# A change to a kernel

A Trainium2 kernel in raw Bass. Each change is traced through the code before it is run; then its result is given, and at the end why.

## The inputs

From the reference program:

~~~python
D_MODEL = 1024
BATCH = 1
SEQ = 1024
DEPTH = 1
N_META = 16
GRID_W = 64
HEAD_DIM = 64
N_Q_HEADS = 8
N_KV_HEADS = 2
GQA_GROUP = N_Q_HEADS // N_KV_HEADS
ATTN_WIDTH = N_Q_HEADS * HEAD_DIM
KV_WIDTH = N_KV_HEADS * HEAD_DIM
FOURIER_GROUPS = 8
FOURIER_GROUP_DIM = 64
FOURIER_WIDTH = FOURIER_GROUPS * FOURIER_GROUP_DIM
MIX_WIDTH = FOURIER_WIDTH + ATTN_WIDTH
IN_WIDTH = 2 * FOURIER_WIDTH + ATTN_WIDTH + 2 * KV_WIDTH + ATTN_WIDTH
SPLIT_POINTS = (FOURIER_WIDTH, 2 * FOURIER_WIDTH, 2 * FOURIER_WIDTH + ATTN_WIDTH,
                2 * FOURIER_WIDTH + ATTN_WIDTH + KV_WIDTH,
                2 * FOURIER_WIDTH + ATTN_WIDTH + 2 * KV_WIDTH)
Q_BLOCK = 128
ROPE_THETA = 10000.0
AXIS_ROT_DIM = HEAD_DIM // 2
AXIS_N_FREQ = AXIS_ROT_DIM // 2
EPS = 1e-6
ATT_HEADS = 8
ATT_WIDTH = ATT_HEADS * HEAD_DIM
CONV_GROUPS = 8
CONV_WIDTH = D_MODEL - ATT_WIDTH
CONV_K = 3
FFN_CONV_K = 3
D_FF = 2816
RMS_EPS = 1e-6
_drawn_inputs = setup_inputs
def setup_inputs(seed=0):
    out = dict(first_inputs(seed))
    for name, value in second_inputs(seed + 1).items():
        if name != "x":
            out[name + "_2"] = value
    return out
def setup_inputs(seed=0):
    import zlib
    import numpy as np
    out = dict(_drawn_inputs(seed))
    spreads = {}
    factors = {'b_fmix': 4.271, 'q_norm_g': 8.0, 'k_norm_g': 8.0}
    for name, (base, spread) in spreads.items():
        noise = np.random.default_rng([zlib.crc32(name.encode()), seed]).standard_normal(out[name].shape)
        drawn = base * np.exp(spread * noise) if base else spread * noise
        out[name] = __import__('jax').numpy.asarray(drawn.astype(out[name].dtype))
    for name, factor in factors.items():
        out[name] = (out[name] * factor).astype(out[name].dtype)
    return out
~~~

## The kernel

This version passes the check below. Parts that the changes do not touch are left out, as marked.

~~~python
from contextlib import ExitStack
import concourse.bass as bass
import numpy as np
from concourse import mybir
F32 = mybir.dt.float32
F32R = mybir.dt.float32r
ALU = mybir.AluOpType
ACT = mybir.ActivationFunctionType
AX = mybir.AxisListType.X
P = 128
D = 1024
KT = D // P
N_TOK = 1024
TT = N_TOK // P
META = 16
# ... lines 16 to 19 left out
KV_HEADS = 2
GROUP = HEADS // KV_HEADS
FW = 512
# ... lines 23 to 27 left out
SLOT = 4 * HALF
# ... lines 29 to 31 left out
KTILES = 9
FF = 2816
FT = FF // P
PAIR = 2 * P
# ... lines 36 to 38 left out
META_VLO = 32
META_LO = 64
META_ROWS = 80
# ... lines 42 to 45 left out
A_GATE_PAIRS = (2, 3, 2, 3)
# ... lines 47 to 64 left out
C_Q = C_FGATE + 4
C_AGATE = C_Q + 4
C_OUT = C_AGATE + 4
# ... lines 68 to 85 left out
U_AGATE = 4
# ... lines 87 to 152 left out
def tm_signals():
# ... lines 154 to 156 left out
    groups += [(KTILES, C_KV + 2), (TT, C_Q + 4), (TT, C_OUT + 4), (TT, C_OUT + 8), (TT, C_V2 + 4),
               (TT, C_OUT2 + 4), (TT, C_OUT2 + 8)]
    out, count = [], 0
    for units, used in groups:
        for u in range(units):
            if used is not None and u == units - 1:
                out.append(("w_used", used))
            else:
                count += 1
                out.append(("tm_mm", count))
    return out
SEMS = """
x_in0 x_in1 x_in2 x_in3 x_in4 x_in5 x_in6 x_in7 x_in8
# ... lines 170 to 176 stand in the diff
causal_in causal_set st_a st_v z_mm z_l z_e z_w wt_mm wt_hi wt_lo av2_mm at_hi at_out ones_set vr_set vh_hi vh_set
mix_half mix_a mix_v cv_pad cv_y cv_st at_st0 at_st1 g_st0 g_st1 ct_in ct_hi ct_done as_in as_hi as_done
gl_in0 gl_in1 gl_sig br_mm mg_free mg_t mr_hi mr_done
gains2_in xr_in0 xr_in1 x2_out x2_stored
dn_mm up_half up_c up_s up_g up_f dn_hi dn_lo dn_ya dn_yv gains3_in xf_in0 xf_in1 f_out f_stored
""".split()
def two_block_kernel(nc, a, const, scratch, out):
    ctx = ExitStack()
    with ctx:
        S = {name: ctx.enter_context(nc.semaphore(name)) for name in SEMS}
        TM = tm_signals()
        base = (nc.sbuf_base + 63) // 64 * 64
        def at(name, shape, first, dt=F32):
            size = int(np.prod(shape[1:]))
            assert first + size <= TOP, (name, first + size, TOP)
            return nc.alloc_sbuf_tensor_at(name, shape, dt, offset=base + 4 * first)
        TOP = (nc.sbuf_top - base) // 4
        WS = at("w_staging", [P, 2, SLOT], 0)
        WR = at("w_ring", [P, 4, 2, SLOT], 2 * SLOT, F32R)
        c0 = 10 * SLOT
        IDENT = at("ident", [P, P], c0)
        VEC = at("vectors", [P, 3, VROWS], c0 + 128)
        SS = at("sumsq", [P, 16], c0 + 288)
        LN = at("ln", [P, 16], c0 + 304)
        YY = at("rsqrt_guess", [P, 16], c0 + 320)
        MM = at("mean", [P, 16], c0 + 336)
        YA = at("newton_a", [P, 16], c0 + 352)
        YB = at("newton_b", [P, 16], c0 + 368)
        RSTD = at("rstd", [P, 16], c0 + 384)
        RX = at("rstd_x", [P, 16], c0 + 400)
        ZERO = at("zero", [P, 8], c0 + 688)
        NB = at("minus_max", [P, 2], c0 + 424)
# ... lines 209 to 213 left out
        R1 = A0
# ... lines 215 to 229 left out
        DE = at("dft", [P, 2, 2, 4, HALF], R1, F32R)
# ... lines 231 to 238 left out
        CHA = at("channel_a", [P, 2, HALF], R1 + 4160)
        FT1 = at("f_out", [P, 4, N_TOK], R2 + 15824)
        A1 = at("u", [P, 2, KT, POS], R1, F32R)
# ... lines 242 to 246 left out
        GE = at("gate_e", [P, 2, N_TOK], R2 + 3584)
        KV = at("k_v", [P, KTILES, PAIR], R2 + 5632)
        QS = at("q_stack", [P, HEADS, N_TOK], R2, F32R)
        KHH = at("k_hi_hi", [P, KV_HEADS, KEYS], R2 + 8192, F32R)
        KLL = at("k_lo_lo", [P, KV_HEADS, KEYS], R2 + 10280, F32R)
        VV = at("v_hi_ones_lo", [P, KTILES, KV_HEADS, 3 * DH], R2 + 12368, F32R)
        T0 = R2 + 15824
        YN = at("normed", [P, FW], T0)
        YC = at("times_cos", [P, FW], T0 + 512)
        YS = at("times_sin", [P, FW], T0 + 1024)
        SQ = at("square", [P, 2, FW], T0 + 4144)
        RQ = at("rotated", [P, 2, FW], T0 + 5168)
        GE2 = at("gate_e2", [P, 2, N_TOK], T0 + 2088)
        PR = at("probs", [P, 2, KEYS], T0)
# ... lines 261 to 267 stand in the diff
        H = at("h", [P, TT, D], R2)
        XR = at("x_again", [P, 2, FW], R2 + 13312)
        GF = at("final_gain", [P, D], R2 + 14336)
        JUNK = at("junk", [P, D], R2 + 15360)
        A2 = at("h2", [P, 2, KT, N_TOK], R1, F32R)
        B = R1 + 16384
        QS2 = [at(f"q2_stack{i}", [P, N_TOK], B + 1024 * i, F32R) for i in range(2)]
        KHH2 = [at(f"k2_hi_hi{i}", [P, N_TOK], B + 2048 + 1024 * i, F32R) for i in range(2)]
        KLL2 = [at(f"k2_lo_lo{i}", [P, N_TOK], B + 4096 + 1024 * i, F32R) for i in range(2)]
        ZL = at("softplus_part", [P, 2, N_TOK], B + 6144)
        ZS = at("softplus", [P, 3, N_TOK], B + 8192)
        WT = at("stick_w_t", [P, 2, TT, 2 * P], B + 11264, F32R)
        VH = at("v2_split", [P, TT, 2, 2, DH], B + 15360, F32R)
        VR = at("v2", [P, TT, FW], B + 17408)
        AT = at("att_out", [P, 2, PAIR], B + 21504)
        GT = at("gate_out", [P, 2, FW], B + 22016)
# ... lines 284 to 290 stand in the diff
        ATC = (at("att_hi", [P, 4, N_TOK], B + 8192, F32R), at("att_lo", [P, 4, N_TOK], B + 17408, F32R))
        GLD = at("merge_gates", [P, 2, 2, N_TOK], B + 12288)
        MT = at("merged", [P, 2, N_TOK], c1)
        MR = at("merged_split", [P, 2, KT, N_TOK], R1, F32R)
# ... lines 295 to 299 left out
        UB = at("up_buf", [P, 2, N_TOK], c1)
        A4 = at("ffn_in", [P, 2, KT, N_TOK], R1, F32R)
        FFT = at("ffn_mid", [P, FT, N_TOK], TOP - FT * N_TOK)
        FS = at("ffn_split", [P, 2, 2, N_TOK], R1, F32R)[:, :, :, 0:FW]
        Y2 = at("ffn_out", [P, 4, D], R1 + 4096)
        XF = at("x2_again", [P, 2, D], R1 + 8192)
        GL = at("last_gain", [P, D], R1 + 10240)
        JUNK3 = at("junk3", [P, D], R1 + 11264)
        PB = ctx.enter_context(nc.psum_tensor("psum", [P, 8, 512], F32))
# ... lines 309 to 314 left out
        def turned_k(u):
            return PB[0:DH, u % 2, 0:PAIR].rearrange("p (g n) -> p g n", n=P)
        def slot(c):
            return WR[:, c % 4, 0, :], WR[:, c % 4, 1, :]
        def plain(r):
            return r.bitcast(F32)
        def tokens_of(u):
            return (META + P * u, P) if u < TT else (0, META)
# ... lines 323 to 327 left out
        def down_ready(eng, half, t):
            if t < 3:
                eng.wait_ge(S["dn_mm"], 3 * half + t + 1)
            else:
                eng.wait_ge(S["w_used"], C_DOWN + FT * (half + 1))
# ... lines 333 to 343 left out
        def mix_ready(eng, u, h):
            if h:
                eng.wait_ge(S["w_used"], C_MIX + u + 1)
# ... lines 347 to 356 left out
        scratch = dict(scratch)
        for name, shape in (("gates", (2, D, N_TOK)), ("att", (512, N_TOK)), ("conv", (512, N_TOK))):
            scratch[name] = nc.dram_tensor(f"scratch_{name}", shape, F32, kind="Internal").ap()
# ... lines 360 to 378 left out
        def _(sp):
# ... lines 380 to 384 left out
            for n, c in enumerate(ORDER):
                if c == 2:
                    small_loads(sp)
                if c == C_BR:
# ... lines 389 to 392 left out
                    for f in range(3):
                        sp.dma_start(ATR[:, f, :], scratch["att"][P * f:P * f + P, :]).then_inc(S["as_in"], 16)
                if c == C_BR + 1:
                    sp.wait_ge(S["z_mm"], STEPS)
                    sp.wait_ge(S["cv_st"], 64)
                    for f in range(4):
                        sp.dma_start(CTR[:, f, :], scratch["conv"][P * f:P * f + P, :]).then_inc(S["ct_in"], 16)
                if n >= 2:
                    sp.wait_ge(S["w_split"], n - 1)
# ... lines 402 to 406 left out
                for first, src in parts:
                    size = int(np.prod(src.shape[1:]))
                    dst = WS[:, n % 2, first:first + size]
                    if len(src.shape) == 3:
                        dst = dst.rearrange("p (k n) -> p k n", k=src.shape[1])
                    sp.dma_start(dst, src).then_inc(S[f"w_staged{n % 2}"], 16)
            with sp.Fori(1, FT) as j:
                for s in range(2):
                    sp.wait_ge(S["w_split"], j * 2 + (C_UP + s - 1))
# ... lines 416 to 418 left out
            for half in range(2):
                with sp.Fori(0, FT // 2) as j:
                    for s in range(2):
                        sp.wait_ge(S["w_split"], j * 2 + (C_DOWN + FT * half + s - 1))
# ... lines 423 to 425 left out
        def _(pool):
            def split(c, s, hi, lo, width, staged, free):
                pool.wait_ge(S[f"w_staged{s}"], staged)
                if free is not None:
                    pool.wait_ge(S["w_used"], free)
                w = width - 8
                pool.tensor_tensor(hi[:, w:width], WS[:, s, w:width], ZERO[:, :], ALU.add)
                pool.tensor_scalar(hi[:, 0:w], WS[:, s, 0:w], 1.0, 0.0, ALU.mult, ALU.add).then_inc(S["w_hi"], 1)
# ... lines 434 to 441 stand in the diff
                staged[c % 2] += 16 * len(w_dram[c][1])
                split(c, c % 2, *slot(c), w_dram[c][0], staged[c % 2], c - 3 if c >= 4 else None)
            pool.wait_ge(S["nt_mm"], N_A1 + KTILES)
            pool.memset(plain(VV[:, TT, :, :]), 0.0).then_inc(S["vv_set"], 1)
            pool.memset(plain(VV[:, 0:TT, :, DH:2 * DH]), 1.0).then_inc(S["vv_set"], 1)
            pool.wait_ge(S["vv_set"], 2)
            pool.memset(plain(VV[0:META, TT, :, DH:2 * DH]), 1.0).then_inc(S["vv_set"], 1)
            pool.memset(plain(VV[META_LO:META_LO + META, TT, :, DH:2 * DH]), 1.0).then_inc(S["vv_set"], 1)
            pool.wait_ge(S["vv_set"], 4)
            def run(c_from, c_to, parts):
                whole = (c_to - c_from) // 4 * 4
                if whole:
                    with pool.Fori(0, whole // 4) as i:
                        for k in range(4):
                            c = c_from + k
                            split(i * 4 + c, c % 2, *slot(c), WCH,
                                  i * (32 * parts) + (staged[c % 2] + 16 * parts * (k // 2 + 1)), i * 4 + (c - 3))
                    for x in range(2):
                        staged[x] += 8 * parts * whole
# ... lines 461 to 467 stand in the diff
                pool.wait_ge(S["o_bank"], p + 1)
                pool.wait_ge(S[f"ag_in{b % 2}"], 16 * (b // 2 + 1))
                pool.tensor_tensor(OT[row, buf, :], OT[row, buf, :], AG[row, b % 2, PAIR * (p % 2):PAIR * (p % 2) + PAIR],
                                   ALU.mult).then_inc(S["o_out"], 1)
            def gated_lo(p):
                row, col, buf = pair_place(p)
# ... lines 474 to 481 stand in the diff
                pool.wait_ge(S["pt_hi"], 3 * i + 3)
                if i >= 7:
# ... lines 484 to 492 stand in the diff
                    gated_lo((i - 9) // 2)
            gated(PAIRS - 3)
            gated_lo(PAIRS - 4)
            gated(PAIRS - 2)
# ... lines 497 to 500 left out
            run(C_OUT + 4, C_BR, 1)
            run(C_BR, C_OUT2, 2)
# ... lines 503 to 511 left out
            run(C_UP + 4, C_END, 1)
        @block.tensor
        def _(pe):
            n_nt, n_tm, n_fm = 0, 0, 0
            def settle(nt=0, tm=0, fm=0):
                for name, count in (("nt_free", nt), ("tm_free", tm), ("fm_free", fm)):
                    if count:
                        pe.wait_ge(S[name], count)
            def three(dst, sh, sl, mh, ml, first, last):
                pe.matmul(dst, sh, mh, start=first, stop=False)
                pe.matmul(dst, sh, ml, start=False, stop=False)
                return pe.matmul(dst, sl, mh, start=False, stop=last)
# ... lines 524 to 531 left out
            def tm_units(t0, units, c0, chunks, ncols, stat, before=None, after=None, follows=False, lead=1):
                def part(u, j):
# ... lines 534 to 539 left out
                    if u == 0:
                        pe.wait_ge(S["w_split"], turn_of(c0 + j) + 1)
# ... lines 542 to 547 left out
                    if u == units - 1:
                        ins.then_inc(S["w_used"], 1)
                    elif j == chunks - 1:
# ... lines 551 to 568 left out
            def fm_unit(c, mov, banks, between=None, halves=range(2)):
                pe.wait_ge(S["w_split"], c + 1)
                sh, sl = slot(c)
                for h in halves:
                    for k in range(KT):
                        mh, ml = mov(k, h)
                        ins = three(PB[:, 2 * banks + h, :], sh[:, P * k:P * k + P], sl[:, P * k:P * k + P],
# ... lines 576 to 581 stand in the diff
            for t in range(KTILES):
                transpose_tile(N_U + t, N_U, N_U, tokens_of(t)[1])
            pe.wait_ge(S["vec_in"], 48)
            for i in range(3):
                ins = pe.transpose(PB[:, 7, VROWS * i:VROWS * (i + 1)], VROW[:, i, :], IDENT[0:VROWS, 0:VROWS])
# ... lines 587 to 602 left out
            for h in range(2):
                for kind in range(2):
                    c = C_DFT + 2 * h + kind
                    pe.wait_ge(S["w_split"], c + 1)
                    mh, ml = slot(c)
                    for ct in range(4):
# ... lines 609 to 615 left out
                        ins.then_inc(S["w_used"] if ct == 3 else S["tm_mm"], 1)
# ... lines 617 to 629 left out
            def kv_unit(u):
# ... lines 631 to 634 left out
                for j in range(2):
                    if u == 0:
                        pe.wait_ge(S["w_split"], C_KV + j + 1)
# ... lines 638 to 642 left out
                    if u == KTILES - 1:
                        ins.then_inc(S["w_used"], 1)
                    elif j:
                        ins.then_inc(S["tm_mm"], 1)
            def turn_k(u):
# ... lines 648 to 653 left out
                ins.then_inc(S["pr_t"], 1)
            def turn_q(u):
# ... lines 656 to 660 left out
                else:
                    pe.wait_ge(S["fm_free"], U_FGATE + 4)
# ... lines 663 to 665 left out
                ins.then_inc(S["pr_t"], 1)
# ... lines 667 to 703 left out
            def turn_probs(i):
                pe.wait_ge(S["sc_exp"], 3 * i + 3)
                for g in range(3):
                    if i:
                        pe.wait_ge(S["pt_lo"], 3 * (i - 1) + g + 1)
# ... lines 709 to 713 left out
            def attend(p, part):
                g = p // 4 // GROUP
                if part == 0:
                    pe.wait_ge(S["pt_lo"], 6 * (p + 1))
                    if p >= 2:
                        pe.wait_ge(S["o_bank"], p - 1)
                dst = PB[:, 6 + p % 2, 0:PAIR]
# ... lines 721 to 723 left out
                    pe.wait_ge(S["pt_meta"], 2 * p + 2)
                for kt in (range(5), range(5, TT))[part]:
                    ph, pl = (PT[:, x, kt, PAIR * (p % 2):PAIR * (p % 2) + PAIR] for x in range(2))
                    pe.matmul(dst, VV[:, kt, g, 0:P], ph, start=kt == 0, stop=False)
# ... lines 728 to 734 stand in the diff
            scores(0)
            settle(fm=U_AGATE + 2)
            fm_unit(C_AGATE + 3, a1_half, A_GATE_PAIRS[3], halves=range(1))
            scores(1)
            settle(fm=U_AGATE + 3)
            turn_probs(0)
            fm_unit(C_AGATE + 3, a1_half, A_GATE_PAIRS[3], halves=range(1, 2))
            for i in range(2, HEADS * TT + 3):
                if i < HEADS * TT:
                    scores(i)
# ... lines 745 to 750 stand in the diff
            def mix_stat(u, j):
                k = MIX_ORDER[j]
                if u == 0 and k < 4:
                    pe.wait_ge(S["mf_done"], k + 1)
                elif u == 0:
# ... lines 756 to 758 left out
            tm_units(T_OUT, TT, C_OUT, 4, FW, mix_stat, lead=2,
                     before=lambda u: pe.wait_ge(S["o_bank"], PAIRS - 3 + u) if 2 <= u < 4 else None)
            tm_units(T_OUT + TT, TT, C_OUT + 4, 4, FW, mix_stat, follows=True, lead=2,
# ... lines 762 to 771 left out
            def mix(count):
                nonlocal at_unit, at_matmul
                for _ in range(count):
                    h, m = divmod(at_matmul, UNIT // 2)
                    k, x = divmod(m, 3)
                    if at_matmul == 0:
                        pe.wait_ge(S["w_split"], C_MIX + at_unit + 1)
# ... lines 779 to 785 left out
                    if m == UNIT // 2 - 1:
                        ins.then_inc(S["w_used" if h else "mix_half"], 1)
# ... lines 788 to 790 left out
            def stick_scores(i):
# ... lines 792 to 799 left out
                for b in range((n + FW - 1) // FW):
                    lo, hi = FW * b, min(n, FW * (b + 1))
# ... lines 802 to 946 left out
        def _(act):
# ... lines 948 to 953 left out
            def link(ins):
                act.wait_ge(S["a_chain"], mark(ins))
            def load_tables():
                act.add_instruction(mybir.InstLoadActFuncSet(
                    name=nc.get_next_instruction_name(), act_func_set_id=EXP_AND_LN,
                    engine=mybir.EngineType.Activation, ins=[], outs=[]))
# ... lines 960 to 1004 left out
            for j in range(2 * KT):
# ... lines 1006 to 1008 left out
                act.activation(AF[:, 0, k, FOLDS * h:FOLDS * h + n], FSUM[:, j % 2, 0:n], ACT.Copy).then_inc(S["fold_hi"], 1)
            act.wait_ge(S["cw_mm"], 1)
            for i in range(2):
                act.activation(CW[:, 0, i, :, :], PB[:, i, :].rearrange("p (j n) -> p j n", j=4),
                               ACT.Copy).then_inc(S["cw_hi"], 1)
            act.wait_ge(S["tail_in"], 16)
            act.activation(TAIL[:, 0, :, :], TAILR[:, :, :], ACT.Copy).then_inc(S["tail_hi"], 1)
            act.wait_ge(S["fpad"], 1)
            for u in range(2 * NF):
                h, _, rows = folded(u)
                ready(T_FIN + u)
                act.activation(FC[0:rows, 0, h, u % NF, :], PB[0:rows, tm_bank(T_FIN + u), :],
                               ACT.Copy).then_inc(S["tm_hi"], 1)
            for h in range(2):
                for m in range(8):
# ... lines 1024 to 1027 left out
                    act.activation(DE[:, 0, m // 4, m % 4, :], PB[:, tm_bank(n), 0:HALF], ACT.Copy).then_inc(S["tm_hi"], 1)
                if h:
                    act.wait_ge(S["w_used"], C_DFT + 4)
                    load_tile(N_A1, 0, x_tile(0))
                    load_tile(N_A1, 1, x_tile(1))
                for j in range(4):
# ... lines 1034 to 1037 left out
                    act.activation(CHA[:, j % 2, :], PB[:, tm_bank(n), 0:HALF], ACT.Identity,
                                   bias=VEC[:, 0, nf + 4 + j:nf + 5 + j]).then_inc(S["ch_a"], 1)
            def kv_copy(u):
                rows = tokens_of(u)[1]
                ready(T_KV + u)
                act.activation(KV[0:rows, u, :], PB[0:rows, tm_bank(T_KV + u), 0:PAIR], ACT.Copy).then_inc(S["tm_free"], 1)
# ... lines 1044 to 1050 left out
            for t in range(KTILES):
# ... lines 1052 to 1056 left out
                act.activation(A1[:, 0, :, first:first + rows], pair_tiles(n % 2)[:, :, 0:rows],
                               ACT.Copy).then_inc(S["nt_hi"], 1)
# ... lines 1059 to 1065 left out
            act.wait_ge(S["vv_set"], 4)
            for u in range(KTILES + 1):
                if u < KTILES:
# ... lines 1069 to 1071 left out
                    act.activation(VV[0:rows, u, :, 0:DH], KV[0:rows, u, P:2 * P].rearrange("p (g d) -> p g d", g=KV_HEADS),
                                   ACT.Copy).then_inc(S["kv_vhi"], 1)
                    if u == TT:
                        act.activation(VV[META_LO:META_LO + META, TT, :, 0:DH],
                                       KV[0:META, TT, P:2 * P].rearrange("p (g d) -> p g d", g=KV_HEADS),
                                       ACT.Copy).then_inc(S["vv_meta"], 1)
                    if u >= 2:
                        k_guess(u)
                if u:
                    first, rows = tokens_of(u - 1)
                    act.wait_ge(S["pr_t"], u)
                    for x in range(2):
                        act.activation(KHH[DH * x:DH * x + DH, :, first:first + rows],
                                       turned_k(u - 1)[:, :, 0:rows], ACT.Copy).then_inc(S["kv_khh"], 1)
            for f in range(4):
                act.wait_ge(S["w_used"], C_FGATE + f + 1)
                if f >= 2:
                    act.wait_ge(S["gate_out"], f - 1)
                act.activation(GE[:, f % 2, :], pair(F_GATE_PAIRS[f]), ACT.Sigmoid).then_inc(S["gate_sig"], 1)
                if f:
                    act.wait_ge(S["gate_out"], f)
                    act.dma_start(scratch["mixed_f"][P * (f - 1):P * f, :], FT1[:, f - 1, :]).then_inc(S["gate_stored"], 16)
            load_tables()
            act.wait_ge(S["gate_out"], 4)
            act.dma_start(scratch["mixed_f"][3 * P:4 * P, :], FT1[:, 3, :]).then_inc(S["f_gate_last"], 16)
            def q_hi(u):
                act.wait_ge(S["pr_t"], KTILES + u + 1)
                act.activation(QS[0:DH, :, P * u:P * u + P], pair_tiles(u % 2)[0:DH, :, :], ACT.Copy).then_inc(S["pr_hi"], 1)
# ... lines 1100 to 1106 left out
                    q_hi(u - 1)
            act.wait_ge(S["gate_stored"], 48)
            act.wait_ge(S["f_gate_last"], 16)
            def a_gate(f):
                act.wait_ge(S["w_used"], C_AGATE + f + 1)
# ... lines 1112 to 1119 stand in the diff
            a_gate(1)
            store_a_gate(0)
            a_gate(2)
            load_tables()
            store_a_gate(1)
            store_a_gate(2)
            def load_a_gate(b):
                h, c = divmod(b, 2)
                r = DH * (h % 2)
                act.dma_start(AG[r:r + DH, b % 2, :], scratch["a_gate"][DH * h:DH * h + DH, FW * c:FW * c + FW])\
                   .then_inc(S[f"ag_in{b % 2}"], 16)
            def probs_hi(i, groups=range(3)):
                t = i % 4
                if t % 2 == 0 and i >= 4:
                    act.wait_ge(S["av_mm"], i // 2 - 1)
# ... lines 1135 to 1145 stand in the diff
                    act.wait_ge(S["o_bank"], p - 1)
                rc = RC[:, PAIR * (p % 2):PAIR * (p % 2) + PAIR]
                link(act.activation(rc, PB[DH:P, 6 + p % 2, 0:PAIR], ACT.Ln))
                act.activation(rc, rc, ACT.Exp, scale=-1.0).then_inc(S["o_inv"], 1)
            def attended_hi(p):
                row, col, buf = pair_place(p)
                act.wait_ge(S["o_out"], p + 1)
                act.activation(MIXA[row, 0, p // 8, col], OT[row, buf, :], ACT.Copy).then_inc(S["o_hi"], 1)
# ... lines 1154 to 1167 stand in the diff
                if i >= 2:
                    probs_hi(i - 1, range(2))
                act.wait_ge(S["sc_max"], i + 1)
                for b in range(3):
                    act.activation(PR[:, i % 2, KPART * b:KPART * (b + 1)], PB[:, b, 0:KPART], ACT.Exp,
# ... lines 1173 to 1178 stand in the diff
                    attended_hi((i - 8) // 2)
                if i == HEADS * TT // 2 + 2:
                    act.dma_start(MFR[:, :, :], scratch["mixed_f"].rearrange("(k p) n -> p k n", p=P)).then_inc(S["mf_in"], 16)
            probs_hi(HEADS * TT - 1)
# ... lines 1183 to 1187 left out
            for f in range(4):
                act.activation(MIXF[:, 0, f, :], MFR[:, f, :], ACT.Copy).then_inc(S["mf_hi"], 1)
# ... lines 1190 to 1203 left out
            def hi_of_tile(n, dst, t):
                act.wait_ge(S["nt_mm"], n + 1)
                act.activation(dst[:, 0, :, P * t:P * t + P], pair_tiles(n % 2), ACT.Copy).then_inc(S["nt_hi"], 1)
            load_tables()
            for s in range(TT + LAG):
# ... lines 1209 to 1213 left out
                if 1 <= s <= TT:
                    t = s - 1
                    act.wait_ge(S["x1_out"], t + 1)
                    act.dma_start(scratch["x1"][P * t:P * t + P, :], H[:, t, :]).then_inc(S["x1_stored"], 16)
# ... lines 1218 to 1222 left out
            for u in range(TT):
                n = T_V2 + u
                ready(n)
                act.activation(VR[:, u, :], PB[:, tm_bank(n), :], ACT.Copy).then_inc(S["tm_free"], 1)
            act.wait_ge(S["causal_in"], 16)
            act.activation(CAUSAL[:, :], CAUSALR[:, :], ACT.Copy).then_inc(S["causal_set"], 1)
            act.activation(IDR[:, :], IDENT[:, :], ACT.Copy).then_inc(S["causal_set"], 1)
            act.wait_ge(S["x1_stored"], 16 * TT)
            act.wait_ge(S["nt_free"], N_A4)
            def stack_hi(u, h):
                kind, cols = MIX[u][0], slice(FW * h, FW * h + FW)
                mix_ready(act, u, h)
                for x in range(2):
                    r = DH * x
                    if kind == "q":
                        act.activation(QS2[x][r:r + DH, cols], mix_bank(h)[r:r + DH, :], ACT.Copy,
                                       scale=DH ** -0.5).then_inc(S["st_a"], 1)
                    else:
                        for q in (r, DH - r):
                            act.activation(KHH2[x][q:q + DH, cols], mix_bank(h)[r:r + DH, :],
                                           ACT.Copy).then_inc(S["st_a"], 1)
            def values_hi(pair_of_heads, x):
# ... lines 1245 to 1247 left out
                act.activation(VH[:, :, x, 0, :], VR[:, :, first:first + DH], ACT.Copy).then_inc(S["vh_hi"], 1)
            def soft_part(i):
# ... lines 1250 to 1256 left out
                act.activation(b, b, ACT.Ln, bias=1.0).then_inc(S["z_l"], 1)
            def weights(i):
                n = P * (stick_tile(i) + 1)
                act.wait_ge(S["z_e"], i + 1)
                act.activation(ZS[:, i % 3, 0:n], ZS[:, i % 3, 0:n], ACT.Exp).then_inc(S["z_w"], 1)
            def x1_rows(t):
                return scratch["x1"][P * t:P * t + P, :]
            def weights_hi(i, g):
# ... lines 1265 to 1272 left out
                act.activation(WT[:, 0, 4 * g:4 * g + w, P * (t % 2):P * (t % 2) + P],
                               PB[:, 4, 0:P * w].rearrange("p (k n) -> p k n", n=P), ACT.Copy).then_inc(S["wt_hi"], 1)
# ... lines 1275 to 1409 left out
            def up_steps(i, last):
                for s in range(4):
# ... lines 1412 to 1418 left out
                    act.activation(UB[:, g, :], pair((s + 2) % 4), ACT.Copy,
                                   scale=VEC[:, 2, bass.ds(i * 2 + (q + FT * g), 1)]).then_inc(S["up_c"], 1)
# ... lines 1421 to 1473 left out
        def _(v):
# ... lines 1475 to 1480 left out
            def link(ins):
                v.wait_ge(S["v_chain"], mark(ins))
            def refine(rows, col, n, scale, dst, step=1):
                jobs[0] += 1
                ss, m, y, ya, yb, dst = (b[0:rows, col:col + step * (n - 1) + 1:step] for b in (SS, MM, YY, YA, YB, dst))
# ... lines 1486 to 1564 left out
            for h in range(2):
                for m in range(8):
                    n = T_DFT + 16 * h + m
                    v.wait_ge(S["tm_hi"], 2 * NF + 8 * h + m + 1)
                    v.tensor_tensor(DE[:, 1, m // 4, m % 4, :], PB[:, tm_bank(n), 0:HALF],
                                    plain(DE[:, 0, m // 4, m % 4, :]), ALU.subtract).then_inc(S["tm_free"], 1)
                skip = META - 1 if h == 0 else 0
                drop = 0 if h == 0 else 1
                for j in range(4):
# ... lines 1574 to 1577 left out
                    v.tensor_tensor(FT1[:, j, k0 + skip - META:k0 + HALF - META], CHA[:, j % 2, skip:HALF],
                                    PB[:, tm_bank(n + 1), skip:HALF], ALU.subtract).then_inc(S["tm_free"], 1)
# ... lines 1580 to 1589 left out
            def rotate_rest(n, m, q, t, rows, nh, src, YN, YC, YS, RQ):
# ... lines 1591 to 1594 left out
                ins = v.tensor_tensor(heads(YN[0:rows, 0:w]), heads(src[0:rows, 0:w]),
# ... lines 1596 to 1606 left out
                if m >= 2:
                    v.wait_ge(S["pr_t"], m - 1)
# ... lines 1609 to 1621 left out
            for u in range(KTILES + 1):
                if u < KTILES:
# ... lines 1624 to 1628 left out
                    mark(v.tensor_tensor(v_lo,
                                         KV[0:rows, u, P:2 * P].rearrange("p (g d) -> p g d", g=KV_HEADS),
                                         plain(VV[0:rows, u, :, 0:DH]), ALU.subtract))
                    if u >= 2:
                        k_rotate(u)
                if u:
                    first, rows = tokens_of(u - 1)
                    v.wait_ge(S["kv_khh"], 2 * u)
                    for x in range(2):
                        v.tensor_tensor(KLL[DH * x:DH * x + DH, :, first:first + rows],
                                        turned_k(u - 1)[:, :, 0:rows],
                                        plain(KHH[0:DH, :, first:first + rows]), ALU.subtract).then_inc(S["kv_kll"], 1)
            v.wait_ge(S["kv_kll"], 2 * KTILES)
            for b in (KHH, KLL):
                v.tensor_copy(b[:, :, POS:KEYS], plain(b[:, :, 0:KEYS - POS])).then_inc(S["kdup"], 1)
            for f in range(4):
                e = GE[:, f % 2, :]
                v.wait_ge(S["gate_sig"], f + 1)
                v.tensor_tensor(e, pair(F_GATE_PAIRS[f]), e, ALU.mult).then_inc(S["fm_free"], 1)
                v.wait_ge(S["fm_free"], f + 1)
                v.tensor_tensor(FT1[:, f, :], FT1[:, f, :], e, ALU.mult).then_inc(S["gate_out"], 1)
            v.wait_ge(S["gate_stored"], 48)
            def q_lo(u):
                cols = slice(P * u, P * u + P)
                v.wait_ge(S["pr_hi"], u + 1)
                v.tensor_tensor(QS[DH:P, :, cols], pair_tiles(u % 2)[0:DH, :, :], plain(QS[0:DH, :, cols]),
                                ALU.subtract).then_inc(S["pr_done"], 1)
# ... lines 1656 to 1658 left out
                    rotate_rest(T_Q + u, KTILES + u, 0, u, P, HEADS, PB[:, tm_bank(T_Q + u), :], YN, YC, YS, RQ)
                if 0 < u < TT:
                    q_lo(u - 1)
            def a_gate(f):
# ... lines 1663 to 1670 stand in the diff
            a_gate(2)
# ... lines 1672 to 1684 stand in the diff
                if p == 0:
                    v.wait_ge(S["gate_stored"], 112)
                if p >= 4:
                    v.wait_ge(S["o_lo"], p - 3)
                v.tensor_tensor(OT[row, buf, :], PB[0:DH, 6 + p % 2, 0:PAIR],
                                RC[:, PAIR * (p % 2):PAIR * (p % 2) + PAIR], ALU.mult).then_inc(S["o_bank"], 1)
            for i in range(HEADS * TT):
# ... lines 1692 to 1699 stand in the diff
                    attended((i - 6) // 2)
                if i:
                    probs_lo(i - 1, range(2, 3))
            probs_lo(HEADS * TT - 1)
            attended(PAIRS - 3)
            attended(PAIRS - 2)
            for f in range(4):
                v.wait_ge(S["mf_hi"], f + 1)
                v.tensor_tensor(MIXF[:, 1, f, :], MFR[:, f, :], plain(MIXF[:, 0, f, :]), ALU.subtract).then_inc(S["mf_done"], 1)
# ... lines 1709 to 1720 left out
            for s in range(TT + LAG):
# ... lines 1722 to 1729 left out
                if s < TT:
                    v.scalar_tensor_tensor(out=H[:, s, :], in0=H[:, s, :], scalar=RX[:, s:s + 1], in1=GF[:, :],
                                           op0=ALU.mult, op1=ALU.mult).then_inc(S["x1_out"], 1)
            def values_lo(pair_of_heads, x):
                first = P * pair_of_heads + DH * x
                v.wait_ge(S["vh_hi"], 2 * pair_of_heads + x + 1)
                v.tensor_tensor(VH[:, :, x, 1, :], VR[:, :, first:first + DH], plain(VH[:, :, x, 0, :]),
                                ALU.subtract).then_inc(S["vh_set"], 1)
            def stack_lo(u, h):
# ... lines 1739 to 1741 left out
                for x in range(2):
                    r = DH * x
                    if kind == "q":
                        v.scalar_tensor_tensor(out=QS2[x][DH - r:P - r, cols], in0=mix_bank(h)[r:r + DH, :],
                                               scalar=DH ** -0.5, in1=plain(QS2[x][r:r + DH, cols]),
                                               op0=ALU.mult, op1=ALU.subtract).then_inc(S["st_v"], 1)
                    else:
                        for q in (r, DH - r):
                            v.tensor_tensor(KLL2[x][q:q + DH, cols], mix_bank(h)[r:r + DH, :],
                                            plain(KHH2[x][r:r + DH, cols]), ALU.subtract).then_inc(S["st_v"], 1)
            def exponent(i):
# ... lines 1753 to 1760 left out
                v.tensor_tensor(s, z, l, ALU.subtract).then_inc(S["z_e"], 1)
            def weights_lo(i, g):
# ... lines 1763 to 1769 left out
                v.tensor_tensor(WT[:, 1, 4 * g:4 * g + w, cols], PB[:, 4, 0:P * w].rearrange("p (k n) -> p k n", n=P),
                                plain(WT[:, 0, 4 * g:4 * g + w, cols]), ALU.subtract).then_inc(S["wt_lo"], 1)
            def attended2(p):
# ... lines 1773 to 1776 left out
                v.tensor_copy(AT[row, p % 2, :], PB[0:DH, 5, 0:PAIR]).then_inc(S["at_hi"], 1)
                v.wait_ge(S["at_hi"], p + 1)
                v.tensor_tensor(AT[row, p % 2, :], PB[DH:P, 5, 0:PAIR], AT[row, p % 2, :], ALU.add).then_inc(S["at_out"], 1)
            nf = 2 * FT
            def evacuate(place):
                for u, h in DONE.get(place, ()):
                    kind, f = MIX[u]
                    cols = slice(FW * h, FW * h + FW)
                    if kind in ("q", "k"):
                        stack_lo(u, h)
                    elif kind == "cx":
# ... lines 1788 to 1790 left out
                        v.tensor_tensor(prod, mix_bank(h), prod, ALU.mult).then_inc(S["mix_v"], 1)
                    elif kind == "cb":
                        mix_ready(v, u, h)
                        v.wait_ge(S["cv_y"], 6 * f + 3 * h + 3)
                        v.tensor_tensor(CY[:, cols], mix_bank(h), CY[:, cols], ALU.mult).then_inc(S["mix_v"], 1)
            def conv_pass(f, h, tap):
                cols = slice(FW * h, FW * h + FW)
                taken = PROD[:, 2 - tap + FW * h:2 - tap + FW * h + FW]
                weight = VEC[:, 2 - tap, nf + f:nf + f + 1]
                if tap == 0:
                    v.wait_ge(S["mix_v"], 4 * f + h + 1)
                    if f and h == 0:
                        v.wait_ge(S["cv_st"], 16 * f)
                    v.tensor_scalar(CY[:, cols], taken, weight, None, ALU.mult).then_inc(S["cv_y"], 1)
                else:
# ... lines 1806 to 1812 stand in the diff
            v.wait_ge(S["ones_set"], 1)
            v.wait_ge(S["cv_pad"], 1)
            evacuate((-1, 2))
            for i in range(STEPS + 1):
# ... lines 1817 to 1834 left out
                elif i % (2 * TT) == 6 and i > 2 * TT:
                    values_lo(i // (2 * TT), 1)
            attended2(PAIRS - 1)
            for f in range(4):
                v.wait_ge(S["ct_hi"], f + 1)
                v.tensor_tensor(CTC[1][:, f, :], CTR[:, f, :], plain(CTC[0][:, f, :]), ALU.subtract).then_inc(S["ct_done"], 1)
            for f in range(4):
                v.wait_ge(S["as_hi"], f + 1)
                v.tensor_tensor(ATC[1][:, f, :], ATR[:, f, :], plain(ATC[0][:, f, :]), ALU.subtract).then_inc(S["as_done"], 1)
            for f in range(KT):
                v.wait_ge(S["gl_sig"], f + 1)
                v.wait_ge(S["br_mm"], f + 1)
                v.tensor_tensor(MT[:, 1, :], pair(branch_pair(f, 0)), GLD[:, f % 2, 1, :], ALU.mult).then_inc(S["mg_free"], 1)
                v.wait_ge(S["w_used"], C_BR + f + 1)
                if f:
                    v.wait_ge(S["mr_done"], f)
                v.tensor_tensor(MT[:, 0, :], pair(branch_pair(f, 1)), GLD[:, f % 2, 0, :], ALU.mult).then_inc(S["mg_free"], 1)
# ... lines 1852 to 1854 left out
                v.tensor_tensor(MR[:, 1, f, :], MT[:, 0, :], plain(MR[:, 0, f, :]), ALU.subtract).then_inc(S["mr_done"], 1)
# ... lines 1856 to 1869 left out
            def up_steps(i, last):
                for s in range(4):
# ... lines 1872 to 1878 left out
                    v.scalar_tensor_tensor(out=UB[:, g, 1:N_TOK], in0=up[:, 0:N_TOK - 1], scalar=w1,
                                           in1=UB[:, g, 1:N_TOK], op0=ALU.mult, op1=ALU.add).then_inc(S["up_s"], 1)
                    v.wait_ge(S["up_s"], i * 4 + (s + 1))
                    v.scalar_tensor_tensor(out=UB[:, g, 2:N_TOK], in0=up[:, 0:N_TOK - 2], scalar=w0,
                                           in1=UB[:, g, 2:N_TOK], op0=ALU.mult, op1=ALU.add).then_inc(S["fm_free"], 1)
                    if g:
                        v.wait_ge(S["up_g"], i * 2 + (q + 1))
                        v.tensor_tensor(FFT[:, bass.ds(i * 2 + q, 1), :].rearrange("p a n -> p (a n)"), UB[:, 0, :],
                                        UB[:, 1, :], ALU.mult).then_inc(S["up_f"], 1)
            def mid_lo(half, j, s):
# ... lines 1889 to 1891 left out
                v.tensor_tensor(FS[:, s, 1, :], src, plain(FS[:, s, 0, :]), ALU.subtract).then_inc(S["dn_lo"], 1)
# ... lines 1893 to 1985 left out
def kernel(**inputs):
# ... lines 1987 to 1997 left out
    scratch = {name: nc.dram_tensor(f"scratch_{name}", shape, F32, kind="Internal").ap()
# ... lines 1999 to 2003 left out
~~~

## The check

Each version is built for the chip and then run in the instruction-level simulator with its race detector on. The run must end, and the outputs must be finite and agree with the reference within bounds. A version can fail by a data race, a semaphore race, a deadlock, NaN or inf, wrong values, a read of memory that it has not written, or a refusal by the build. The simulator fills memory that was never written with NaN and refuses most reads of bytes that still belong to an earlier tile.

## Change 1, to the kernel above

~~~diff
--- before.py
+++ after.py
@@ -170,7 +170,7 @@
 zero_set w_staged0 w_staged1 w_hi w_split w_used tm_mm tm_free fm_free nt_in0 nt_in1 nt_xn nt_mm nt_hi nt_free
 v_chain a_chain rs_ss rs_y consts vec_zero vec_in vec_t vec_done rope_in cw_zero cw_in cw_mm cw_hi cw_done
 fold_sum fold_hi fold_done fpad tm_hi tail_in tail_hi tail_done ch_a ch_out
-gate_sig gate_out gate_stored f_gate_last vv_set
+gate_sig gate3_half gate3_sig gate_half gate_out gate_stored f_gate_last vv_set
 pr_sq pr_rope pr_t pr_hi pr_done kv_khh kv_kll kv_vhi vv_meta kdup
 sc_mm sc_max sc_exp pt_mm pt_zero pt_hi pt_lo pt_meta av_mm ag_in0 ag_in1 o_inv o_bank o_out o_hi o_lo
 mf_in mf_hi mf_done op_in0 op_in1 gains_in x1_out x1_stored
@@ -261,7 +261,8 @@
         AG = at("a_gate", [P, 2, FW], T0 + 2088)
         RC = at("row_sum_inv", [DH, FW], T0 + 3112)
         OT = at("attended", [P, 4, PAIR], T0 + 3624)
-        PT = at("probs_t", [P, 2, KTILES, 4 * P], R1, F32R)
+        PT = at("probs_t", [P, 2, TT, 4 * P], R1, F32R)
+        PTM = at("probs_t_meta", [P, 4 * P], T0 + 4648, F32R)
         MIXA = at("mixed_a", [P, 2, 4, N_TOK], R1 + 9216, F32R)
         MFR = at("mixed_f_raw", [P, 4, N_TOK], R2)
         MIXF = at("mixed_f", [P, 2, 4, N_TOK], R1, F32R)
@@ -284,7 +285,7 @@
         PROD = at("cc_cx", [P, N_TOK + 2], c1)
         CY = at("conv_y", [P, N_TOK], c1 + 1032)
         CAUSALR = at("causal_raw", [P, P], c1 + 2056)
-        ONE = at("one", [P, 1], c0 + 416)
+        ONE = at("one", [P, 2], c0 + 416)
         CTR = at("conv_raw", [P, 4, N_TOK], B)
         CTC = (at("conv_hi", [P, 4, N_TOK], B + 4096, F32R), at("conv_lo", [P, 4, N_TOK], B, F32R))
         ATR = at("att_raw", [P, 4, N_TOK], B + 17408)
@@ -434,8 +435,9 @@
                 pool.wait_ge(S["w_hi"], c + 1)
                 pool.tensor_tensor(lo[:, 0:width], WS[:, s, 0:width], plain(hi[:, 0:width]),
                                    ALU.subtract).then_inc(S["w_split"], 1)
+            pool.memset(ONE[:, 1:2], 1.0).then_inc(S["zero_set"], 1)
             pool.memset(ZERO[:, :], 0.0).then_inc(S["zero_set"], 1)
-            pool.wait_ge(S["zero_set"], 1)
+            pool.wait_ge(S["zero_set"], 2)
             peeled = C_KV + 4
             staged = [0, 0]
             for c in range(peeled):
@@ -461,7 +463,8 @@
                 for c in range(c_from + whole, c_to):
                     staged[c % 2] += 16 * parts
                     split(c, c % 2, *slot(c), WCH, staged[c % 2], c - 3)
-            run(peeled, C_OUT + 4, 1)
+            run(peeled, C_OUT + 3, 1)
+            pool.wait_ge(S["w_split"], C_OUT + 3)
             def gated(p):
                 row, _, buf = pair_place(p)
                 b = p // 2
@@ -474,8 +477,8 @@
                 pool.wait_ge(S["o_hi"], p + 1)
                 pool.tensor_tensor(MIXA[row, 1, p // 8, col], OT[row, buf, :], plain(MIXA[row, 0, p // 8, col]),
                                    ALU.subtract).then_inc(S["o_lo"], 1)
-            pool.wait_ge(S["w_used"], C_OUT)
-            pool.memset(plain(PT[:, 0, TT, :]), 0.0).then_inc(S["pt_zero"], 1)
+            pool.wait_ge(S["pr_t"], KTILES + TT)
+            pool.memset(plain(PTM[:, :]), 0.0).then_inc(S["pt_zero"], 1)
             pool.wait_ge(S["pt_zero"], 1)
             for i in range(STEPS):
                 t = slice(P * (i % 4), P * (i % 4) + P)
@@ -484,9 +487,12 @@
                     pool.wait_ge(S["o_out"], (i - 7) // 2 + 1)
                 if i >= 10:
                     pool.wait_ge(S["o_lo"], (i - 10) // 2 + 1)
-                pool.tensor_scalar(PT[META_VLO:META_VLO + META, 0, TT, t], plain(PT[0:META, 0, TT, t]), 1.0, 0.0,
+                pool.tensor_scalar(PTM[META_VLO:META_VLO + META, t], plain(PTM[0:META, t]), 1.0, 0.0,
                                    ALU.mult, ALU.add).then_inc(S["pt_meta"], 1)
                 pool.wait_ge(S["pt_meta"], i + 1)
+                if i == 1:
+                    run(C_OUT + 3, C_OUT + 4, 1)
+                    pool.wait_ge(S["w_split"], C_OUT + 4)
                 if i >= 6 and i % 2 == 0:
                     gated((i - 6) // 2)
                 if i >= 9 and i % 2:
@@ -576,6 +582,8 @@
                                     mh, ml, k == 0, k == KT - 1)
                         if h == 1 and k == KT - 1:
                             ins.then_inc(S["w_used"], 1)
+                        elif c == C_AGATE + 3 and k == KT - 1:
+                            ins.then_inc(S["gate3_half"], 1)
                         if between is not None:
                             between(KT * h + k)
             pe.wait_ge(S["consts"], 16 * N_CONSTS)
@@ -728,7 +736,7 @@
                     pe.matmul(dst[0:DH, :], VV[:, kt, g, P:P + DH], ph, start=False, stop=False)
                     pe.matmul(dst, VV[:, kt, g, 0:P], pl, start=False, stop=False)
                 if part:
-                    pe.matmul(dst, VV[0:META_ROWS, TT, g, 0:P], PT[0:META_ROWS, 0, TT, PAIR * (p % 2):PAIR * (p % 2) + PAIR],
+                    pe.matmul(dst, VV[0:META_ROWS, TT, g, 0:P], PTM[0:META_ROWS, PAIR * (p % 2):PAIR * (p % 2) + PAIR],
                               start=False, stop=True).then_inc(S["av_mm"], 1)
             pe.wait_ge(S["kdup"], 2)
             pe.wait_ge(S["pr_done"], TT)
@@ -745,6 +753,8 @@
                 if i <= HEADS * TT:
                     turn_probs(i - 1)
                 if i == 3:
+                    pe.wait_ge(S["gate_half"], 1)
+                elif i == 5:
                     settle(fm=U_AGATE + 4)
                 if i >= 3:
                     attend((i - 3) // 2, (i - 3) % 2)
@@ -1112,8 +1122,19 @@
                 if f >= 2:
                     act.wait_ge(S["gate_stored"], 64 if f == 2 else 96)
                 act.activation(GE2[:, f % 2, :], pair(A_GATE_PAIRS[f]), ACT.Sigmoid).then_inc(S["gate_sig"], 1)
+            def a_gate_half(h):
+                if h:
+                    act.wait_ge(S["w_used"], C_AGATE + 4)
+                else:
+                    act.wait_ge(S["gate_stored"], 96)
+                    act.wait_ge(S["zero_set"], 2)
+                    act.wait_ge(S["gate3_half"], 1)
+                e = GE2[:, 1, FW * h:FW * h + FW]
+                link(act.activation(e, PB[:, 2 * A_GATE_PAIRS[3] + h, :], ACT.Exp, scale=-1.0))
+                link(act.activation(e, e, ACT.Ln, bias=ONE[:, 1:2]))
+                act.activation(e, e, ACT.Exp, scale=-1.0).then_inc(S["gate3_sig"], 1)
             def store_a_gate(f):
-                act.wait_ge(S["gate_out"], 4 + f + 1)
+                act.wait_ge(S["fm_free"], U_AGATE + f + 1)
                 act.dma_start(scratch["a_gate"][P * f:P * f + P, :], GE2[:, f % 2, :]).then_inc(S["gate_stored"], 16)
             a_gate(0)
             q_hi(TT - 1)
@@ -1135,11 +1156,11 @@
                 for g in groups:
                     n = 3 * i + g
                     act.wait_ge(S["pt_mm"], n + 1)
-                    rows = P if g < 2 else META
-                    kts = slice(4 * g, min(4 * g + 4, KTILES))
-                    act.activation(PT[0:rows, 0, kts, P * t:P * t + P],
-                                   PB[0:rows, 3 + g, 0:P * (4 if g < 2 else 1)].rearrange("p (k n) -> p k n", n=P),
-                                   ACT.Copy).then_inc(S["pt_hi"], 1)
+                    if g == 2:
+                        act.activation(PTM[0:META, P * t:P * t + P], PB[0:META, 5, 0:P], ACT.Copy).then_inc(S["pt_hi"], 1)
+                    else:
+                        act.activation(PT[:, 0, 4 * g:4 * g + 4, P * t:P * t + P],
+                                       PB[:, 3 + g, :].rearrange("p (k n) -> p k n", n=P), ACT.Copy).then_inc(S["pt_hi"], 1)
             def row_sum_inv(p):
                 act.wait_ge(S["av_mm"], p + 1)
                 if p >= 2:
@@ -1154,14 +1175,15 @@
                 if p % 2 and p // 2 + 2 < 2 * HEADS:
                     load_a_gate(p // 2 + 2)
             for i in range(HEADS * TT):
+                if i == 1:
+                    a_gate_half(0)
                 if i == 2:
+                    act.wait_ge(S["w_used"], C_OUT)
                     act.wait_ge(S["pt_zero"], 1)
                     probs_hi(0)
-                    a_gate(3)
-                    load_tables()
-                if i == 4:
+                if i == 5:
                     store_a_gate(3)
-                if i == 5:
+                if i == 6:
                     act.wait_ge(S["gate_stored"], 112)
                     load_a_gate(0)
                     load_a_gate(1)
@@ -1173,6 +1195,8 @@
                                    bias=NB[:, i % 2:i % 2 + 1], scale=-1.0).then_inc(S["sc_exp"], 1)
                 if i >= 2:
                     probs_hi(i - 1, range(2, 3))
+                if i == 3:
+                    a_gate_half(1)
                 if i >= 5 and i % 2:
                     row_sum_inv((i - 5) // 2)
                 if i >= 8 and i % 2 == 0:
@@ -1663,8 +1687,10 @@
                 e = GE2[:, f % 2, :]
                 v.wait_ge(S["gate_sig"], 4 + f + 1)
                 v.tensor_tensor(e, pair(A_GATE_PAIRS[f]), e, ALU.mult).then_inc(S["fm_free"], 1)
-                v.wait_ge(S["fm_free"], 4 + f + 1)
-                v.tensor_scalar(e, e, 1.0, None, ALU.mult).then_inc(S["gate_out"], 1)
+            def a_gate_half(h):
+                e = GE2[:, 1, FW * h:FW * h + FW]
+                v.wait_ge(S["gate3_sig"], h + 1)
+                v.tensor_tensor(e, PB[:, 2 * A_GATE_PAIRS[3] + h, :], e, ALU.mult).then_inc(S["fm_free" if h else "gate_half"], 1)
             a_gate(0)
             q_lo(TT - 1)
             a_gate(1)
@@ -1672,13 +1698,14 @@
             def probs_lo(i, groups=range(3)):
                 t = i % 4
                 for g in groups:
-                    rows = P if g < 2 else META
-                    kts = slice(4 * g, min(4 * g + 4, KTILES))
                     v.wait_ge(S["pt_hi"], 3 * i + g + 1)
-                    lo = PT[:, 1, kts, P * t:P * t + P] if g < 2 else PT[META_LO:META_ROWS, 0, kts, P * t:P * t + P]
-                    v.tensor_tensor(lo,
-                                    PB[0:rows, 3 + g, 0:P * (4 if g < 2 else 1)].rearrange("p (k n) -> p k n", n=P),
-                                    plain(PT[0:rows, 0, kts, P * t:P * t + P]), ALU.subtract).then_inc(S["pt_lo"], 1)
+                    if g == 2:
+                        v.tensor_tensor(PTM[META_LO:META_ROWS, P * t:P * t + P], PB[0:META, 5, 0:P],
+                                        plain(PTM[0:META, P * t:P * t + P]), ALU.subtract).then_inc(S["pt_lo"], 1)
+                    else:
+                        kts = slice(4 * g, 4 * g + 4)
+                        v.tensor_tensor(PT[:, 1, kts, P * t:P * t + P], PB[:, 3 + g, :].rearrange("p (k n) -> p k n", n=P),
+                                        plain(PT[:, 0, kts, P * t:P * t + P]), ALU.subtract).then_inc(S["pt_lo"], 1)
             def attended(p):
                 row, col, buf = pair_place(p)
                 v.wait_ge(S["o_inv"], p + 1)
@@ -1692,8 +1719,10 @@
                 v.wait_ge(S["sc_mm"], i + 1)
                 v.tensor_reduce(NB[:, i % 2:i % 2 + 1], PB[:, 0:3, 0:KPART], mybir.AxisListType.XY,
                                 ALU.min).then_inc(S["sc_max"], 1)
-                if i == 3:
-                    a_gate(3)
+                if i == 1:
+                    a_gate_half(0)
+                elif i == 4:
+                    a_gate_half(1)
                 if i:
                     probs_lo(i - 1, range(2))
                 if i >= 6 and i % 2 == 0:
@@ -1806,7 +1835,7 @@
                     v.wait_ge(S["cv_y"], 6 * f + 3 * h + tap)
                     v.scalar_tensor_tensor(out=CY[:, cols], in0=taken, scalar=weight, in1=CY[:, cols],
                                            op0=ALU.mult, op1=ALU.add).then_inc(S["cv_y"], 1)
-            v.memset(ONE[:, :], 1.0).then_inc(S["ones_set"], 1)
+            v.memset(ONE[:, 0:1], 1.0).then_inc(S["ones_set"], 1)
             v.memset(PROD[:, 0:2], 0.0).then_inc(S["cv_pad"], 1)
             values_lo(0, 0)
             values_lo(0, 1)
~~~

### Trace

1. The diff in order.
- SEMS: adds `gate3_half`, `gate3_sig`, `gate_half`.
- `PT` shrinks from 9 to 8 k tiles. New `PTM` is [P, 512] at T0 + 4648.
- `ONE` grows to two columns at c0 + 416.
- Pool sets `ONE[:, 1:2]`, and `zero_set` now reaches 2.
- Pool weight splits stop at C_OUT + 3, and chunk C_OUT + 3 moves to step i == 1. The zero fill targets `PTM` after `pr_t`.
- PE: `fm_unit` signals the first half of gate 3. The meta matmul reads `PTM`. At i == 3 it waits for `gate_half`, at i == 5 for `fm_free`.
- ACT: `a_gate_half` uses Exp, Ln, Exp. `store_a_gate` waits on `fm_free`. The store moves from i == 4 to 5, and the 112 wait with the loads from 5 to 6.
- DVE: the gate multiply by 1.0 goes, gate 3 runs in halves at i == 1 and 4, and `probs_lo` uses `PTM`. The `ONE` memset is narrowed.

2. Space around T0, in words. KHH spans 10280 − 8192 = 2088 = 2·KEYS, so `PR` is T0..2088. `GE2` is 2088..4136, with buffer 1 at 3112..4136. `AG` is 2088..3112, `RC` 3112..3624, `OT` 3624..4648, `PTM` 4648..5160. `SQ` is 4144..5168, so `PTM` lies over `SQ`. Does the zero fill hit live squares? Pool waits `pr_t` ≥ KTILES + TT, the last q transpose. That transpose consumes rotated data that DVE derives after the squares are used. Rotation internals are partly left out, but every printed user precedes that count. `PTM` ends before `RQ` at 5168.

3. Who writes `PTM` before it is read? The fill covers all partitions. ACT waits `pt_zero` before `probs_hi(0)` and writes rows 0:16. Pool copies to 32:48 after `pt_hi` 3i+3, and DVE writes 64:80 after `pt_hi`. The matmul reads rows 0:80, the rest being zero. It waits `pt_meta` 2p+2 and `pt_lo` 6(p+1). Reuse of a column block at i+4 waits for `av_mm`. Closed.

4. `PT` lies over `A1`, which gate 3 still reads. The old fill waited `w_used` C_OUT on Pool. Now ACT waits it itself at i == 2 before the first `PT` write, and DVE's low writes follow `pt_hi`. Closed.

5. Pool chunks. Chunk C_OUT+2 needs `w_used` C_OUT−1, which does not include gate 3. Chunk C_OUT+3 needs C_OUT, and it is placed after `pt_hi` 6 at i == 1, where that count has been reached. `run` with one chunk has whole = 0 and adds 16 to `staged[c % 2]`, so the totals agree. Its slot is (C_OUT+3) % 4, the slot of chunk C_OUT−1, free by then. Closed.

6. `ONE[:, 1:2]`: Pool writes it, and ACT waits `zero_set` 2 before the Ln with that bias. Buffers at lines 209 to 213 and the readers of column 0 are left out, so nothing is concluded from them. The columns occupy 416..418, between `RX` and `NB`. The table set is the Exp and Ln one, loaded after `a_gate(2)`, so dropping the later load is harmless.

7. Can the start deadlock?
- PE: scores(0), half 0 into bank 6 with `gate3_half` = 1, scores(1), `turn_probs(0)` after `sc_exp` 3, half 1 into bank 7 with `w_used` = C_OUT.
- ACT i = 0 gives `sc_exp` 3. ACT i = 1 does half 0, then waits `sc_max` 2, which DVE raises before its own half 0.
- ACT i = 2 gets C_OUT and gives `pt_hi` 1..3. DVE i = 1 then gives `pt_lo` 1..3, which `turn_probs(1)` needs.
- ACT half 1 comes at the end of i = 3. DVE half 1 is at i = 4, after `sc_mm` 5 from scores(4), which PE issues before its `fm_free` wait at i == 5. No cycle appears.

8. Banks 6 and 7. attend(0) writes bank 6 at PE i = 3 after `gate_half` 1, and DVE's read of bank 6 follows ACT's through `gate3_sig`. attend(1) writes bank 7 at i = 5 after `fm_free` 8. No bank conflict.

9. Does `store_a_gate(3)` see both halves? It waits `fm_free` U_AGATE + 4 = 8, raised by DVE's half 1. Half 0 raised `gate_half`; PE waited for it before scores(4), and DVE waited `sc_mm` 5 before half 1. Both writes are ordered before the DMA. Stores 0 to 2 wait 5, 6, 7, raised by the multiplies that write `GE2`. Half 0 overwrites buffer 1 only after `gate_stored` 96. Closed.

10. What reuses `GE2` buffer 1 after store 3? ACT i == 5 issues `act.dma_start(scratch["a_gate"]..., GE2[:, f % 2, :])` with f = 3, which reads words T0+3112..4136 on all partitions. Its completion takes `gate_stored` from 96 to 112. Who waits for 112 before writing there?
- `AG` loads: ACT i == 6, after the wait. They also occupy buffer 0's words.
- `OT`, 3624..4648: first `attended(0)`, with `if p == 0: v.wait_ge(S["gate_stored"], 112)`. Closed.
- `RC`, 3112..3624 on partitions 0:64: `row_sum_inv(0)` runs under `if i >= 5 and i % 2`, with (5−5)//2 = 0, so at ACT i = 5.

11. `row_sum_inv(0)` followed. It waits `av_mm` ≥ 1, and `o_bank` only for p ≥ 2. Then it writes `rc = RC[:, 0:256]` by Ln. Those words are T0+3112..3368 on partitions 0..63, exactly the start of `GE2[:, 1, :]`. In the old order the store was issued at i == 4 and `gate_stored` 112 was awaited at the top of i == 5, before this write. Now the store is at the top of i == 5 and the 112 wait at the top of i == 6, after the write.

12. Could another wait at ACT i = 5 carry the store's completion? `probs_hi(4)` waits `av_mm` 1 and `pt_mm`, then come `sc_max` 6 and the exps, then `av_mm` 1. PE waits `gate_half` and `fm_free`, not `gate_stored`. DVE's first 112 wait is in `attended(0)` at its i == 6, after it raises `sc_max` 6. Pool's gate work comes later. None carries it. Issuing the DMA from the ACT queue gives no order: the Trainium skill's DMA page says the usable order is the completion semaphore. The DMA's read and ACT's write therefore have no edge.

13. Weighing. Allocation, start-up waits, halves and bank handover close. The fault is the unordered pair in steps 10 to 12: the gate store reading `GE2` buffer 1 against the Ln writing `RC`. It exists on every schedule as a missing order, even where the exps in between give the DMA time to finish, so a race detector should report it before any value is compared. The forecast is a data race in SBUF.

Verdict before the run: it fails with a data race (chance of passing: 4 in 100).

### Result

The version failed with a data race.

~~~text
RaceCondition: Single-core race (core 0)
WRITE(row_sum_inv_109) without proper synchronization with prior op READ(gate_e2_106) that updates gate_stored to 112, but this WRITE only waited on gate_stored >= 96. The prior op is SDMA packets on HWDGE queue of Activation (qActDynamicHW) engines 0,1,2,3,4,5,6,7,8,9,10,11,12,13,14,15 (#23 on engine 0).
Prior Instruction I-11468 : ACT DMACopy wait:S[fm_free]>=8 out=[dt.float32@scratch_a_gate_set+393216:[[1024, 128], [1, 1024]]] in=[dt.float32@gate_e2_106_set+1024:[[2048, 128], [1, 1024]]] queue=qActDynamicHW mode=Copy oob_is_err=True cce_op=AluOpType.bypass single_packet=False ant_dge_precooked=True  update:S[gate_stored]+=16
Current Instruction I-11482 : ACT Activation wait:S[av_mm]>=1 out=[dt.float32@row_sum_inv_109_set:[[512, 64], [1, 256]]] in=[dt.float32@psum_set+265216:[[4096, 64], [1, 256]], 0, 1, 0] func=ActivationFunctionType.Ln  update:S[a_chain]++1
~~~

## Trying a fix

Steps 10 to 12 found this. `row_sum_inv_109` is `RC`, `gate_e2_106` at +1024 is `GE2` buffer 1: the Ln write knows only `gate_stored` 96, while store 3 raises 112. A repair supplies the 112 wait before the first `RC` write.

~~~diff
--- before.py
+++ after.py
@@ -1163,4 +1163,6 @@
                                        PB[:, 3 + g, :].rearrange("p (k n) -> p k n", n=P), ACT.Copy).then_inc(S["pt_hi"], 1)
             def row_sum_inv(p):
+                if p == 0:
+                    act.wait_ge(S["gate_stored"], 112)
                 act.wait_ge(S["av_mm"], p + 1)
                 if p >= 2:
~~~

The wait stands after store 3 and before the first Ln, so every `RC` write follows the DMA's read. It cannot deadlock: the store is issued earlier in the same iteration and needs only `fm_free` 8, which DVE raises at i == 4. `AG` and `OT` keep their 112 waits. The remaining risk is a second fault hidden behind the first, in `PTM` over the left-out users of `SQ` or in `ONE`; nothing printed points to one. Chance of passing: 85 in 100.

The patched version passed the check.

The run confirms that waiting for 112 in `row_sum_inv(0)` cures the race and that no second fault showed; nothing was run on a chip. The patch gives up the overlap of the last gate store with `row_sum_inv(0)`, but keeps the one with the exps of trip 5. The 112 wait at `i == 6` now holds nothing back and could be dropped. `AG` and `OT` need no mend.

## Why change 1 failed

The deciding rule is on the Trainium skill's DMA page: only the full completion increment shows that a DMA has finished, and issuing it from ACT's own queue does not order the compute that ACT does next. Before the change the store was issued at `i == 4`, and the 112 wait opened `i == 5`, ahead of `row_sum_inv(0)`. A chip is exposed too: a late read would store corrupted gates. The exps in between may often hide it (not run).

The trace in hindsight. The forecast was right. Step 11 decided it, by placing the Ln write to `RC` in trip 5 and the 112 wait in trip 6, and step 12 ruled out an order carried by another wait; both hold. Steps 2 and 6 lean partly on left-out lines, the rotation and the other readers of `ONE`, and say so. The patched version passes with `PTM`, the split gate, the deferred weight chunk and the bank handover unchanged, which settles those doubts for the simulator.

To carry over. When a DMA store and its completion wait are moved later in a software-pipelined loop, list every buffer that overlays the DMA's source and check that each compute write to it that follows the store, including one on the issuing engine, is still ordered after a wait for the full count.
